# A change to a kernel

A Trainium2 kernel in raw Bass. Each change is traced through the code before it is run; then its result is given, and at the end why.

## The inputs

From the reference program:

~~~python
D_MODEL = 1024
BATCH = 1
SEQ = 256
DEPTH = 2
D_FF = 2816
D_MIX = D_MODEL
POOL_CH = D_MIX // 2
POOL_WINDOWS = (2, 4, 8, 16)
POOL_GROUPS = len(POOL_WINDOWS)
POOL_GC = POOL_CH // POOL_GROUPS
CONV_CH = D_MIX - POOL_CH
CONV_WIDTH = 31
AB_IN = POOL_CH + 2 * CONV_CH
SGU_CH = D_MIX
SGU_HEADS = 8
SGU_HC = SGU_CH // SGU_HEADS
CHUNK = 128
N_EVEN = (DEPTH + 1) // 2
N_ODD = DEPTH // 2
EPS = 1e-6
kernel_name = "hybrid_pool_conv_sgu_macaron"
_drawn_inputs = setup_inputs
def setup_inputs(seed: int = 0) -> dict:
    key = jax.random.key(seed)
    ks = iter(jax.random.split(key, 32))
    def nrm(shape, scale):
        return jax.random.normal(next(ks), shape, jnp.float32) * scale
    def gain(shape):
        return 1.0 + nrm(shape, 0.05)
    return {
        "x": nrm((BATCH, SEQ, D_MODEL), 1.0),
        "ffn1_norm": gain((DEPTH, D_MODEL)),
        "ffn1_w_in": nrm((DEPTH, D_MODEL, 2 * D_FF), D_MODEL ** -0.5),
        "ffn1_w_out": nrm((DEPTH, D_FF, D_MODEL), D_FF ** -0.5),
        "mix_norm": gain((DEPTH, D_MODEL)),
        "ffn2_norm": gain((DEPTH, D_MODEL)),
        "ffn2_w_in": nrm((DEPTH, D_MODEL, 2 * D_FF), D_MODEL ** -0.5),
        "ffn2_w_out": nrm((DEPTH, D_FF, D_MODEL), D_FF ** -0.5),
        "ab_w_in": nrm((N_EVEN, D_MODEL, AB_IN), D_MODEL ** -0.5),
        "pool_w": nrm((N_EVEN, POOL_GROUPS, POOL_GC, POOL_GC), POOL_GC ** -0.5),
        "pool_b": nrm((N_EVEN, POOL_GROUPS, POOL_GC), 0.02),
        "pool_scale": 0.5 + nrm((N_EVEN, POOL_CH), 0.05),
        "conv_w": nrm((N_EVEN, CONV_WIDTH, CONV_CH), CONV_WIDTH ** -0.5),
        "conv_b": nrm((N_EVEN, CONV_CH), 0.02),
        "conv_ln_g": gain((N_EVEN, CONV_CH)),
        "conv_ln_b": nrm((N_EVEN, CONV_CH), 0.02),
        "ab_w_out": nrm((N_EVEN, D_MIX, D_MODEL), D_MIX ** -0.5),
        "sgu_w_in": nrm((N_ODD, D_MODEL, 2 * SGU_CH), D_MODEL ** -0.5),
        "sgu_ln_g": gain((N_ODD, SGU_CH)),
        "sgu_ln_b": nrm((N_ODD, SGU_CH), 0.02),
        "sgu_w": nrm((N_ODD, SGU_HEADS, CHUNK, CHUNK), CHUNK ** -0.5),
        "sgu_b": 1.0 + nrm((N_ODD, SGU_HEADS, CHUNK), 0.05),
        "sgu_w_out": nrm((N_ODD, SGU_CH, D_MODEL), SGU_CH ** -0.5),
        "final_norm": gain((D_MODEL,)),
    }
def setup_inputs(seed=0):
    import zlib
    import numpy as np
    out = dict(_drawn_inputs(seed))
    spreads = {}
    factors = {'pool_b': 7.805,
     'conv_b': 3.172,
     'conv_ln_b': 6.462,
     'sgu_ln_g': 3.727,
     'sgu_ln_b': 8.0,
     'sgu_b': 3.485}
    for name, (base, spread) in spreads.items():
        noise = np.random.default_rng([zlib.crc32(name.encode()), seed]).standard_normal(out[name].shape)
        drawn = base * np.exp(spread * noise) if base else spread * noise
        out[name] = __import__('jax').numpy.asarray(drawn.astype(out[name].dtype))
    for name, factor in factors.items():
        out[name] = (out[name] * factor).astype(out[name].dtype)
    return out
~~~

## The kernel

This version passes the check below. Parts that the changes do not touch are left out, as marked.

~~~python
from contextlib import ExitStack
import concourse.bass as bass
from concourse import mybir
ALU = mybir.AluOpType
ACT = mybir.ActivationFunctionType
F32 = mybir.dt.float32
F32R = mybir.dt.float32r
I32 = mybir.dt.int32
P = 128
EPS = 1e-6
POOL_WINDOWS = (2, 4, 8, 16)
WARM_UP = 4
SLAB = 2048
WIDTH = 256
WIDE = 512
RAW = 3
RING = 6
def at(count, per, i):
    return count if i is None else i * per + count
def hybrid_trunk(nc, x, ffn1_norm, ffn1_w_in, ffn1_w_out, mix_norm, ffn2_norm, ffn2_w_in, ffn2_w_out,
                 ab_w_in, pool_w, pool_b, pool_scale, conv_w, conv_b, conv_ln_g, conv_ln_b, ab_w_out,
                 sgu_w_in, sgu_ln_g, sgu_ln_b, sgu_w, sgu_b, sgu_w_out, final_norm, out):
    _, T, D = x.shape
    TT = T // P
    KD = D // P
    FF = ffn1_w_out.shape[1]
    STEPS = FF // WIDTH
    POOL_CH = pool_scale.shape[1]
    CONV_CH = conv_b.shape[1]
    TAPS = conv_w.shape[1]
    CT = CONV_CH // P
    G = len(POOL_WINDOWS)
    HEADS = sgu_w.shape[1]
    HALF = D // 2
    assert TT == 2 and KD * WIDTH == SLAB and 2 * D == SLAB and STEPS == 11
    assert ffn1_norm.shape[0] == 2 and POOL_CH == G * P and CT == 4 and HEADS == 8 and G == 4
    FFN_SLABS, MIX0_SLABS, MIX1_SLABS = 3 * STEPS, 10, 12
    stages = [("ffn", ffn1_w_in[0], ffn1_w_out[0], ffn1_norm[0]), ("mix0", None, None, mix_norm[0]),
              ("ffn", ffn2_w_in[0], ffn2_w_out[0], ffn2_norm[0]),
              ("ffn", ffn1_w_in[1], ffn1_w_out[1], ffn1_norm[1]), ("mix1", None, None, mix_norm[1]),
              ("ffn", ffn2_w_in[1], ffn2_w_out[1], ffn2_norm[1])]
    gains = [s[3] for s in stages] + [final_norm]
    slabs_of = {"ffn": FFN_SLABS, "mix0": MIX0_SLABS, "mix1": MIX1_SLABS}
    banks_of = {"ffn": STEPS, "mix0": 4, "mix1": 4}
    units_of = {"ffn": STEPS, "mix0": 2, "mix1": 2}
    gated_of = {"ffn": 2 * STEPS, "mix0": 2, "mix1": 0}
    base, fill0, ffn0, unit0, gated0 = [0], [0], [0], [0], [0]
    for kind, *_ in stages:
        base.append(base[-1] + slabs_of[kind])
        fill0.append(fill0[-1] + banks_of[kind])
        ffn0.append(ffn0[-1] + (STEPS if kind == "ffn" else 0))
        unit0.append(unit0[-1] + units_of[kind])
        gated0.append(gated0[-1] + gated_of[kind])
    TOTAL = base[-1]
    order = []
    for k, (kind, *_) in enumerate(stages):
        order += [("norm", k, t, h) for t in range(TT) for h in ((0, 1) if k else (1,))]
        if kind == "mix0":
# ... lines 59 to 66 left out
    with ExitStack() as ctx:
        def sb(name, shape, dt=F32):
            return ctx.enter_context(nc.sbuf_tensor(name, shape, dt))
        def sem(name):
            return ctx.enter_context(nc.semaphore(name))
# ... lines 72 to 75 left out
        xs = sb("xs", [P, TT, D])
# ... lines 77 to 99 left out
        ROOTS = 2 * (len(stages) + 1) + 2
        CONSTS = 11
        ga = ctx.enter_context(nc.psum_tensor("ga", [P, 2, T], F32))
        ub = ctx.enter_context(nc.psum_tensor("ub", [P, 2, T], F32))
        row = [b[:, :, :].rearrange("p a b -> p (a b)") for b in (ga, ub)]
        acc = [[ctx.enter_context(nc.psum_tensor(f"acc{t}{h}", [P, HALF], F32)) for h in range(2)]
               for t in range(TT)]
        tp = [ctx.enter_context(nc.psum_tensor(f"tp{b}", [P, 512], F32)) for b in range(2)]
        LEAD = TAPS - 1
        o = 0
        def space(n, rows=P):
            nonlocal o
            o += n
            assert o <= scratch.shape[1]
            return scratch[0:rows, o - n:o]
# ... lines 115 to 127 left out
        EARLY, PE_TAPS, SEEDS = 10, 21, 8
        PAIRS = (TAPS - SEEDS - 1) // 2
# ... lines 130 to 142 left out
        DIAGS = 2 * KD
        gain_rows = xs[0:KD, 1, HALF:HALF + P]
        def gain_count(k):
            return 16 * (k // 2 + k % 2)
        TURNS = STEPS - 1
        Q = 32
        blocks = xs[:, 0, 0:WIDE].rearrange("p (b c t j) -> p b c t j", b=4, c=2, t=TT)
        block_rows = xs[:, 0, 0:WIDE].rearrange("p (b f) -> p b f", b=4)
        turn_rows = xs[:, 1, 0:WIDE].rearrange("p (a f) -> p a f", a=4)
        turn = xs[:, 1, 0:WIDE].rearrange("p (a m j) -> p m a j", a=4, m=2 * TT)
        def by_quarters(tile, slot):
            return tile[:, 2 * slot:2 * slot + 2, :].rearrange("p c (t a j) -> p (c t) a j", t=TT, a=4)
        def tap_diag(m):
            m %= DIAGS
            if m < 2:
                return spare[:, m * P:(m + 1) * P]
            return (xs if m < KD else gain)[:, 1, m % KD * P:(m % KD + 1) * P]
# ... lines 160 to 185 left out
        gated = sem("gated")
        blocks_ready = sem("blocks_ready")
        turn_landed = sem("turn_landed")
        hidden_full = sem("hidden_full")
        ga_free = sem("ga_free")
# ... lines 191 to 198 left out
        ms_ready = sem("ms_ready")
# ... lines 200 to 231 left out
        def _(sp):
            def load(n, dst, src, i=None):
                if n >= RAW or i is not None:
                    sp.wait_ge(lo_split, at(n - RAW + 1, RING, i))
                for a in range(2):
                    sp.dma_start(dst(raw[:, n % RAW, :])[a], src[a]).then_inc(raw_landed[n % RAW], 16)
            def whole(slab, width):
                both = slab.rearrange("p (c n) -> p c n", n=width)
                k = SLAB // width // 2
                return both[:, 0:k], both[:, k:2 * k]
            def load_in(n, w, o, i=None):
                src = in_view(w)[:, :, o:o + WIDTH]
                load(n, lambda slab: whole(slab, WIDTH), (src[:, 0:KD // 2], src[:, KD // 2:]), i)
            def load_out(n, w, c, i=None):
                src = out_view(w)[:, c, :]
                load(n, lambda slab: whole(slab, D), (src[:, 0:1], src[:, 1:2]), i)
            def load_rows(n, w, half, o, i=None):
                src = in_view(w)[:, 4 * half:4 * half + 4]
                def columns(slab):
                    both = slab.rearrange("p (c n) -> p c n", n=WIDE)
                    return both[:, :, 0:WIDTH], both[:, :, WIDTH:]
                load(n, columns, [src[:, :, c] for c in o], i)
            def gain_load(k):
                if k >= 3:
                    sp.wait_ge(xs_ready, 4 * (k - 2))
                if k == 3:
                    sp.wait_ge(slab_used, base[2])
                sp.dma_start(gain[:, k % 2, :], gains[k].rearrange("(a d) -> a d", a=1).broadcast_to([P, D]))\
                    .then_inc(gain_landed[k % 2], 16)
            def in_view(w):
                return w.rearrange("(c p) n -> p c n", p=P)
            def out_view(w):
                return w.rearrange("(c p) n -> p c n", p=P)
            def pair(o, other, i=None):
                if i is None:
                    return slice(o, o + WIDTH), slice(o + other, o + other + WIDTH)
                return bass.ds(i * (2 * WIDTH) + o, WIDTH), bass.ds(i * (2 * WIDTH) + (o + other), WIDTH)
            def load_x(t, h):
                c = slice(h * HALF, (h + 1) * HALF)
                sp.dma_start(xres[:, t, c], x[0, t * P:(t + 1) * P, c]).then_inc(x_landed[t][h], 16)
            def load_quarters(n, w, half, o):
                src = in_view(w)[:, 4 * half:4 * half + 4]
                slab = raw[:, n, :].rearrange("p (c n) -> p c n", n=WIDE)
                for a, landed in ((0, early_landed[n]), (2, raw_landed[n])):
                    for j, c in enumerate(o):
                        sp.dma_start(slab[:, a:a + 2, j * WIDTH:(j + 1) * WIDTH], src[:, a:a + 2, c])\
                            .then_inc(landed, 16)
            for k, (kind, w_in, w_out, _) in enumerate(stages):
                b = base[k]
                if kind == "ffn":
                    if k == 0:
                        load_x(0, 0)
                        load_quarters(0, w_in, 0, pair(0, FF))
                        load_x(1, 0)
                        load_x(0, 1)
                        load_x(1, 1)
                        load_quarters(1, w_in, 1, pair(0, FF))
                    else:
                        load_rows(b, w_in, 0, pair(0, FF))
                        load_rows(b + 1, w_in, 1, pair(0, FF))
                    def turn(i, run):
                        for j in range(2):
                            n, s = b + 2 + 3 * j, 1 + j
                            for a in range(2):
                                load_rows(n + a, w_in, a, pair(s * WIDTH, FF, i), run)
                            load_out(n + 2, w_out, bass.ds(i * 4 + 2 * (s - 1), 2), run)
                    turn(0, None)
                    if k == 0:
                        sp.dma_start(pw, pool_w[0].rearrange("g c d -> c g d")).then_inc(mix0_landed, 16)
                        sp.dma_start(tap_rows, conv_w[0]).then_inc(mix0_landed, 16)
                        rows = [pool_b[0], pool_scale[0].rearrange("(c p) -> c p", p=P),
                                conv_b[0].rearrange("(c p) -> c p", p=P),
                                conv_ln_g[0].rearrange("(c p) -> c p", p=P),
                                conv_ln_b[0].rearrange("(c p) -> c p", p=P)]
                        for r, src in enumerate(rows):
                            sp.dma_start(col_rows[r * CT:(r + 1) * CT, :], src).then_inc(mix0_landed, 16)
                    with sp.Fori(1, (STEPS - 3) // 2) as i:
                        turn(i, i)
                    if k == 2:
                        sp.wait_ge(slab_used, base[2])
                        sp.dma_start(ln_g, sgu_ln_g[0].rearrange("(a d) -> a d", a=1).broadcast_to([P, D]))\
                            .then_inc(mix1_landed, 16)
                        sp.dma_start(ln_b, sgu_ln_b[0].rearrange("(a d) -> a d", a=1).broadcast_to([P, D]))\
                            .then_inc(mix1_landed, 16)
                        sp.dma_start(scratch[:, 4096:4096 + HEADS * P],
                                     sgu_b[0].rearrange("(a h) s -> a (h s)", a=1).broadcast_to([P, HEADS * P]))\
                            .then_inc(mix1_landed, 16)
                    n = b + 2 + 3 * (STEPS - 3)
                    for s in (STEPS - 2, STEPS - 1):
                        for a in range(2):
                            load_rows(n + a, w_in, a, pair(s * WIDTH, FF))
                        n += 2
                    for s in range(STEPS - 3, STEPS):
                        load_out(n, w_out, slice(2 * s, 2 * s + 2))
                        n += 1
                elif kind == "mix0":
                    gate, a = POOL_CH + CONV_CH, POOL_CH
                    for j in range(2):
                        load_rows(b + j, ab_w_in[0], j, pair(gate, a - gate))
                    for j, c in enumerate((gate + WIDTH, a + WIDTH)):
                        load_in(b + 2 + j, ab_w_in[0], c)
                    for j in range(2):
                        load_rows(b + 4 + j, ab_w_in[0], j, pair(0, WIDTH))
                    for j in range(4):
                        load_out(b + 6 + j, ab_w_out[0], slice(2 * j, 2 * j + 2))
                else:
                    for j in range(2):
                        for a in range(2):
                            load_rows(b + 2 * j + a, sgu_w_in[0], a, pair(D + j * WIDE, WIDTH))
                    for j in range(4):
                        load_in(b + 4 + j, sgu_w_in[0], j * WIDTH)
                    sp.wait_ge(slab_used, b)
                    sp.dma_start(spatial_w, sgu_w[0].rearrange("h s t -> s h t"))\
                        .then_inc(spatial_landed, 16)
                    for j in range(4):
                        load_out(b + 8 + j, sgu_w_out[0], slice(2 * j, 2 * j + 2))
                gain_load(k + 1)
            for t in range(TT):
                for h in range(2):
                    sp.wait_ge(scaled[h], t + 1)
                    sp.dma_start(out[0, t * P:(t + 1) * P, h * HALF:(h + 1) * HALF],
                                 xs[:, t, h * HALF:(h + 1) * HALF]).then_inc(out_landed, 16)
            sp.wait_ge(out_landed, 16 * 2 * TT)
        @block.gpsimd
        def _(pool):
# ... lines 357 to 361 left out
            pool.affine_select(out=ident[:, :], in_=ident[:, :], compare_op=ALU.not_equal, fill=1.0,
                               base=0, pattern=[[-1, P]], channel_multiplier=1).then_inc(consts, 1)
            for g, w in enumerate(POOL_WINDOWS):
                pool.memset(window[:, g, :, :], 1.0 / w).then_inc(consts, 1)
            pool.memset(conv_in[:, :, 0:LEAD], 0.0).then_inc(consts, 1)
            pool.iota(cnt_i[:, :], pattern=[[1, 16]], base=1, channel_multiplier=0).then_inc(consts, 1)
            def windows():
                pool.wait_ge(share_done, G + 2)
                n = 0
                for lo, hi in ((0, 2), (2, 3)):
                    part = window[:, :, lo:hi, :].rearrange("p g b t -> p g (b t)")
                    pool.affine_select(out=part, in_=part, compare_op=ALU.is_ge, fill=0.0, base=0,
                                       pattern=[[0, G], [1, (hi - lo) * P]], channel_multiplier=-1)\
                        .then_inc(pool_step, 1)
                    n += 1
                pool.wait_ge(pool_step, n)
                for lo, hi in ((0, 2), (2, 3)):
                    for g, w in enumerate(POOL_WINDOWS):
                        part = window[:, g, lo:hi, :].rearrange("p b t -> p (b t)")
                        pool.affine_select(out=part, in_=part, compare_op=ALU.is_ge, fill=0.0, base=w - 1,
                                           pattern=[[-1, (hi - lo) * P]], channel_multiplier=1)\
                            .then_inc(pool_step, 1)
# ... lines 384 to 391 left out
            def root(lo, hi):
                nonlocal seen
                seen += 1
                pool.wait_ge(eps_ready, seen)
                pool.tensor_tensor(rstd[:, lo:hi], ms_eps[:, lo:hi], minus_half[:, lo:hi], ALU.pow)\
                    .then_inc(rstd_ready, 1)
            for k in range(len(stages) + 1):
                for t in range(TT):
                    root(t, t + 1)
                if k == 0:
                    windows()
                kind = stages[k][0] if k < len(stages) else None
                if kind == "mix0":
                    def low_part(n):
                        pool.wait_ge(lo_split, n)
                        pool.wait_ge(hi_split, n + 1)
                        pool.tensor_tensor(w_lo[:, n % RING, :], raw[:, n % RAW, :],
                                           w_hi[:, n % RING, :].bitcast(F32), ALU.subtract).then_inc(lo_split, 1)
                    for n in (5, 6, 7):
                        low_part(base[k] + n)
                    pool.wait_ge(conv_step, tap_done[CT - 1])
                    for n in range(PAIRS):
                        pool.wait_ge(product_ready, 2 * n + 3)
                        if n:
                            pool.wait_ge(added, n)
                        pool.tensor_tensor(pair_sums, pair_sums, products[n % len(products)], ALU.add)\
                            .then_inc(added, 1)
                    pool.wait_ge(added, PAIRS)
                    pool.tensor_tensor(y[:, CT - 1, :], pair_sums[:, 0, :], pair_sums[:, 1, :], ALU.add)\
                        .then_inc(added, 1)
                    low_part(base[k] + 8)
                    root(0, TT)
                if kind == "mix1":
                    pool.wait_ge(spatial_landed, 16)
                    pool.affine_select(out=spatial_w, in_=spatial_w, compare_op=ALU.is_ge, fill=0.0, base=0,
                                       pattern=[[0, HEADS], [-1, P]], channel_multiplier=1)\
                        .then_inc(mask_ready, 1)
                    root(0, TT)
        @block.scalar
        def _(act):
# ... lines 432 to 435 left out
            def split(n, i=None):
                act.wait_ge(raw_landed[n % RAW], at(32 * (n // RAW + 1), 32 * RING // RAW, i))
                if n >= RING:
                    act.wait_ge(slab_used, at(n - RING + 1, RING, i))
                act.activation(w_hi[:, n % RING, :], raw[:, n % RAW, :], ACT.Copy).then_inc(hi_split, 1)
            def split_to(n):
                nonlocal nxt
                while nxt <= min(n, TOTAL - 1):
                    split(nxt)
                    nxt += 1
            def norm(k, t):
                for h in range(2):
                    act.wait_ge(x_ready, 4 * (k - 1) + 2 * t + h + 1)
                    act.activation(xs[:, t, h * HALF:(h + 1) * HALF], xres[:, t, h * HALF:(h + 1) * HALF],
                                   ACT.Square, scale=float(D) ** -0.5,
                                   accum_out=ms[:, t, h:h + 1]).then_inc(ms_ready, 1)
                for h in range(2):
                    n = small[("norm", k, t, h)]
                    act.wait_ge(small_full, n + 1)
                    act.activation(xn_hi[:, 4 * h:4 * h + 4, t * P:(t + 1) * P],
                                   tp[n % 2][:, :].rearrange("p (c t) -> p c t", c=4), ACT.Copy)\
                        .then_inc(xn_hi_ready, 1)
            def piece(n, lo, hi, landed):
                act.wait_ge(landed, 32)
                act.activation(w_hi[:, n, lo:hi], raw[:, n, lo:hi], ACT.Copy)\
                    .then_inc(hi_split if hi == SLAB else hi_piece, 1)
            def square(t, h):
                act.wait_ge(x_landed[t][h], 16)
                c = slice(h * HALF, (h + 1) * HALF)
                act.activation(xs[:, t, c], xres[:, t, c], ACT.Square, scale=float(D) ** -0.5,
                               accum_out=ms[:, t, h:h + 1]).then_inc(ms_ready, 1)
            def chunk_hi(c, t, bank, a):
                return act.activation(xn_hi[:, c, t * P:(t + 1) * P], bank[:, a * P:(a + 1) * P], ACT.Copy,
                                      scale=gain_cols[:, c:c + 1])
            def pair_hi(t, p):
                act.wait_ge(pair_full, 2 * t + p + 1)
                chunk_hi(2 * p, t, acc[t][p], 0)
                chunk_hi(2 * p + 1, t, acc[t][p], 1).then_inc(first_hi, 1)
            def second_hi(t):
                n = small[("norm", 0, t, 1)]
                act.wait_ge(small_full, n + 1)
                for a in range(3):
                    chunk_hi(4 + a, t, tp[n % 2], a)
                chunk_hi(7, t, tp[n % 2], 3).then_inc(first_hi, 1)
# ... lines 480 to 504 left out
            def final(t):
                last = len(stages)
                for h in range(2):
                    act.wait_ge(x_ready, 4 * (last - 1) + 2 * t + h + 1)
                    c, o = slice(h * HALF, (h + 1) * HALF), (2 * t + h) * HALF
                    act.activation(scratch[:, o:o + HALF], xres[:, t, c], ACT.Square, scale=float(D) ** -0.5,
                                   accum_out=ms[:, t, h:h + 1]).then_inc(ms_ready, 1)
                act.wait_ge(gained, 2 * t + 2)
                act.wait_ge(rstd_ready, ROOTS - 1 + t)
                act.activation(xs[:, t, HALF:], xs[:, t, HALF:], ACT.Copy, scale=rstd[:, t:t + 1])\
                    .then_inc(scaled[1], 1)
            def gate(n, f, func, i=None, per=2):
                act.wait_ge(slab_used, at(n + 1, RING, i))
                if f:
                    act.wait_ge(ub_free, at(f, per, i))
                act.activation(sgh[:, 0, :, :], ga[:, :, :], func).then_inc(ga_free, 1)
            def gate_rows(t, n, r, f, func, i=None, per=2, scaled=False):
                if t == 0:
                    act.wait_ge(first_rows, at(r + 1, per, i))
                else:
                    act.wait_ge(slab_used, at(n + 2, RING, i))
                if f:
                    act.wait_ge((ga_free, ub_free)[t], at(f, per, i))
                if scaled:
                    if n == 0:
                        act.wait_ge(rstd_ready, t + 1)
                    act.activation(sgh[:, 0, t, :], row[t][:, 0:WIDTH], func, scale=rstd[:, t:t + 1])\
                        .then_inc(gated, 1)
                else:
                    act.activation(sgh[:, 0, t, :], row[t][:, 0:WIDTH], func).then_inc(gated, 1)
            def to_turn(d, i=None):
                act.wait_ge(blocks_ready, at(2 * d, 2 * TT, i))
                for a in range(4):
                    act.dma_start(turn_rows[:, a, :], block_rows[Q * a:Q * (a + 1)]).then_inc(turn_landed, 16)
            def hidden_hi(slot, d, i=None):
                act.wait_ge(turn_landed, at(64 * d, 128, i))
                act.activation(by_quarters(act_hi, slot), turn, ACT.Copy).then_inc(h_hi_done, 1)
            def last_hi(count):
                act.wait_ge(hidden_full, count)
                act.activation(act_hi[:, 4:6, :], tp[0][:, :].rearrange("p (j t) -> p j t", j=2),
                               ACT.Copy).then_inc(h_hi_done, 1)
            for k, (kind, *_) in enumerate(stages):
                b, f = base[k], fill0[k]
                if k == 0:
                    opening()
                else:
                    norm(k, 0)
                    split_to(b)
                    norm(k, 1)
                    split_to(b + (1 if kind == "ffn" else 3))
                r, e = unit0[k], ffn0[k]
                if kind == "ffn":
                    late = k == 0
                    if k:
                        gate_rows(0, b, r, f, ACT.Silu)
                        split_to(b + 3)
                        gate_rows(1, b, r, f, ACT.Silu)
                    split_to(b + 4)
                    d = e // STEPS * TURNS
                    to_turn(d + 1)
                    split_to(b + 5)
                    with act.Fori(0, (STEPS - 3) // 2) as i:
                        for j in range(2):
                            n, s = b + 2 + 3 * j, 1 + j
                            hidden_hi(j, d + s, i)
                            split(n + 4, i)
                            gate_rows(0, n, r + s, f + s, ACT.Silu, i, scaled=late)
                            gate_rows(1, n, r + s, f + s, ACT.Silu, i, scaled=late)
                            split(n + 5, i)
                            to_turn(d + s + 1, i)
                            split(n + 6, i)
                    nxt += 3 * (STEPS - 3)
                    n = b + 2 + 3 * (STEPS - 3)
                    for s in (STEPS - 2, STEPS - 1):
                        hidden_hi((s - 1) % 2, d + s)
                        split_to(n + 5)
                        gate_rows(0, n, r + s, f + s, ACT.Silu, scaled=late)
                        gate_rows(1, n, r + s, f + s, ACT.Silu, scaled=late)
                        if s == STEPS - 1:
                            last_hi(e // STEPS + 1)
                        else:
                            split_to(n + 6)
                            to_turn(d + TURNS)
                        split_to(n + 7)
                        n += 2
                elif kind == "mix0":
                    gate_rows(0, b, r, f, ACT.Sigmoid)
                    gate_rows(1, b, r, f, ACT.Sigmoid)
                    split_to(b + 4)
                    n = small[("hidden", k)]
                    act.wait_ge(small_full, n + 1)
                    act.wait_ge(consts, CONSTS)
                    act.activation(conv_in[:, 0:2, LEAD:], tp[n % 2][:, :].rearrange("p (j t) -> p j t", j=2),
                                   ACT.Copy).then_inc(small_free, 1)
                    split_to(b + 5)
                    def build_taps(lo, hi):
                        for m in range(lo, hi):
                            if m >= DIAGS:
                                act.wait_ge(tap_used, m - DIAGS + 1)
                            c, q = pe_taps[m]
                            act.activation(tap_diag(m), ident[:, :], ACT.Copy, scale=taps[:, c, q:q + 1])\
                                .then_inc(tap_built, 1)
                    def multiply(lo, hi):
                        for m in range(lo, hi):
                            n, a = (m - 1) // 2, (m - 1) % 2
                            if n >= len(products) and a == 0:
                                act.wait_ge(added, n - len(products) + 1)
                            to = products[n % len(products)][:, a, :] if m else pair_sums[:, 1, :]
                            q = SEEDS + m
                            act.activation(to, conv_in[:, CT - 1, q:q + T], ACT.Copy,
                                           scale=taps[:, CT - 1, q:q + 1]).then_inc(product_ready, 1)
                    def rows_out(t):
                        if t == 0:
                            act.wait_ge(first_rows, r + 2)
                        else:
                            act.wait_ge(slab_used, b + 6)
                        act.activation(u[:, t, :], row[t], ACT.Copy).then_inc((ga_free, ub_free)[t], 1)
                    def pooled_out(j):
                        n = small[("pooled", j)]
                        act.wait_ge(small_full, n + 1)
                        act.activation(pooled[:, 2 * j:2 * j + 2, :],
                                       tp[n % 2][:, :].rearrange("p (g t) -> p g t", g=2), ACT.Copy)\
                            .then_inc(small_free, 1)
                    def pool_out(j):
                        n = small[("pool", j)]
                        act.wait_ge(small_full, n + 1)
                        for a, done in ((0, mixed_ready), (1, small_free)):
                            g = 2 * j + a
                            act.activation(mixed[:, g, :], tp[n % 2][:, a * T:(a + 1) * T], ACT.Identity,
                                           bias=pool_bias[:, g:g + 1], scale=cols[:, 1, g:g + 1]).then_inc(done, 1)
                        act.wait_ge(mixed_ready, j + 1)
                        act.wait_ge(small_free, n + 1)
                        act.activation(act_hi[:, 2 * j:2 * j + 2, :], mixed[:, 2 * j:2 * j + 2, :], ACT.Copy)\
                            .then_inc(mix_hi, 1)
# ... lines 639 to 705 left out
        def _(dve):
# ... lines 707 to 710 left out
            def split(n, i=None):
                dve.wait_ge(hi_split, at(n + 1, RING, i))
                dve.tensor_tensor(w_lo[:, n % RING, :], raw[:, n % RAW, :], w_hi[:, n % RING, :].bitcast(F32),
                                  ALU.subtract).then_inc(lo_split, 1)
            def split_to(n):
                nonlocal nxt
                while nxt <= min(n, TOTAL - 1):
                    split(nxt)
                    nxt += 1
            def own(instruction):
                nonlocal steps
                steps += 1
                instruction.then_inc(dve_step, 1)
                return steps
            def root_wait(value):
                nonlocal roots
                roots += 1
                value.then_inc(eps_ready, 1)
                dve.wait_ge(rstd_ready, roots)
            def norm(k, t):
                scale = 0.5 if stages[k - 1][0] == "ffn" else 1.0
                if t == 0:
                    dve.wait_ge(first_out, k)
                else:
                    dve.wait_ge(slab_used, base[k])
                for h in range(2):
                    xh = xres[:, t, h * HALF:(h + 1) * HALF]
# ... lines 738 to 755 left out
            def final(t):
                last = len(stages)
                if t == 0:
                    dve.wait_ge(first_out, last)
                for h in range(2):
                    if t == 1:
                        if h == 0:
                            dve.wait_ge(half_out, 1)
                        else:
                            dve.wait_ge(slab_used, base[last])
                    xh = xres[:, t, h * HALF:(h + 1) * HALF]
                    dve.scalar_tensor_tensor(out=xh, in0=acc[t][h][:, :], scalar=0.5, in1=xh,
# ... lines 768 to 780 left out
            def piece(n, lo, hi, count):
                if hi == SLAB:
                    dve.wait_ge(hi_split, count)
                else:
                    dve.wait_ge(hi_piece, count)
                dve.tensor_tensor(w_lo[:, n, lo:hi], raw[:, n, lo:hi], w_hi[:, n, lo:hi].bitcast(F32),
                                  ALU.subtract).then_inc(lo_split if hi == SLAB else lo_piece, 1)
            def chunk_lo(c, t, bank, a):
                tok = slice(t * P, (t + 1) * P)
                return dve.scalar_tensor_tensor(out=xn_lo[:, c, tok], in0=bank[:, a * P:(a + 1) * P],
                                                scalar=gain_cols[:, c:c + 1], in1=xn_hi[:, c, tok].bitcast(F32),
                                                op0=ALU.mult, op1=ALU.subtract)
            def pair_lo(t, p):
                dve.wait_ge(first_hi, 2 * t + p + 1)
                chunk_lo(2 * p, t, acc[t][p], 0)
                chunk_lo(2 * p + 1, t, acc[t][p], 1).then_inc(first_lo, 1)
            def second_lo(t):
                n = small[("norm", 0, t, 1)]
                dve.wait_ge(first_hi, 5 + t)
                for a in range(3):
                    chunk_lo(4 + a, t, tp[n % 2], a)
                chunk_lo(7, t, tp[n % 2], 3).then_inc(small_free, 1)
            def mean_eps(t, squares):
                nonlocal roots
                roots += 1
                dve.wait_ge(ms_ready, squares)
                dve.tensor_scalar(ms_eps[:, t:t + 1], ms[:, t, 0:1], ms[:, t, 1:2], EPS, ALU.add, ALU.add)\
                    .then_inc(eps_ready, 1)
# ... lines 809 to 834 left out
            def product(n, f, out):
                dve.wait_ge(slab_used, n + 1)
                dve.wait_ge(ga_free, f + 1)
                dve.tensor_tensor(out, ub[:, :, :], sgh[:, 0, :, :], ALU.mult).then_inc(ub_free, 1)
            def product_rows(t, g, turned=0, i=None, scaled=False):
                if turned and t == 0:
                    dve.wait_ge(hidden_full, turned)
                dve.wait_ge(gated, at(g + t + 1, 4, i))
                if scaled:
                    if g == 0:
                        dve.wait_ge(rstd_ready, t + 1)
                    dve.scalar_tensor_tensor(out=sgh[:, 1, t, :], in0=row[t][:, WIDTH:WIDE],
                                             scalar=rstd[:, t:t + 1], in1=sgh[:, 0, t, :], op0=ALU.mult,
                                             op1=ALU.mult).then_inc((ga_free, ub_free)[t], 1)
                else:
                    dve.tensor_tensor(sgh[:, 1, t, :], row[t][:, WIDTH:WIDE], sgh[:, 0, t, :], ALU.mult)\
                        .then_inc((ga_free, ub_free)[t], 1)
            def to_blocks(t, f, i=None):
                dve.wait_ge((ga_free, ub_free)[t], at(f + 1, 2, i))
                dve.transpose(blocks[:, :, :, t, :].rearrange("p b c j -> p c b j"),
                              sgh[:, 1, t, :].rearrange("p (c i b) -> p c b i", c=2, b=4))\
                    .then_inc(blocks_ready, 1)
            def hidden_lo(slot, e, i=None):
                dve.wait_ge(h_hi_done, at(e + 1, 2, i))
                dve.tensor_tensor(by_quarters(act_lo, slot), turn, by_quarters(act_hi, slot).bitcast(F32),
                                  ALU.subtract).then_inc(h_done, 1)
            def last_lo(e):
                dve.wait_ge(h_hi_done, e + 1)
                dve.tensor_tensor(act_lo[:, 4:6, :], tp[0][:, :].rearrange("p (j t) -> p j t", j=2),
                                  act_hi[:, 4:6, :].bitcast(F32), ALU.subtract).then_inc(h_done, 1)
            def shares():
                dve.wait_ge(consts, CONSTS)
                for g, w in enumerate(POOL_WINDOWS):
                    dve.tensor_scalar(share[:, g, :], cnt_i[:, :], float(w), None, ALU.min)\
                        .then_inc(share_done, 1)
                dve.wait_ge(share_done, G)
                dve.reciprocal(share[:, :, :], share[:, :, :]).then_inc(share_done, 1)
                dve.wait_ge(share_done, G + 1)
                dve.tensor_copy(window[:, :, 0, 0:16], share[:, :, :]).then_inc(share_done, 1)
            for k, (kind, *_) in enumerate(stages):
                b, f, e = base[k], fill0[k], ffn0[k]
                if k == 0:
                    opening()
                else:
                    norm(k, 0)
                    split_to(b)
                    norm(k, 1)
                    split_to(b + (1 if kind == "ffn" else 3))
                g = gated0[k]
                if kind == "ffn":
# ... lines 885 to 1041 left out
        def _(pe):
            def three(dst, s_hi, s_lo, m_hi, m_lo, start, stop):
                pe.matmul(dst, s_hi, m_hi, start=start, stop=False)
                pe.matmul(dst, s_hi, m_lo, start=False, stop=False)
                return pe.matmul(dst, s_lo, m_hi, start=False, stop=stop)
            def slab_ready(n, i=None):
                pe.wait_ge(lo_split, at(n + 1, RING, i))
            def slab_in(n, bank, between=None):
                for j in range(2):
                    if between is not None and j == 1:
                        between()
                    for c in range(KD):
                        o = c * WIDTH + j * P
                        mm = three(bank[:, j, :], w_hi[:, n % RING, o:o + P], w_lo[:, n % RING, o:o + P],
                                   xn_hi[:, c, :], xn_lo[:, c, :], c == 0, c == KD - 1)
                return mm
            def rows_in(n, t, half, fresh=None, between=None):
                tok = slice(t * P, (t + 1) * P)
                if fresh is not None:
                    pe.wait_ge(small_free, fresh + half + 1)
                for a in range(4):
                    if between is not None and a in between:
                        between[a]()
                    c, o = 4 * half + a, slice(a * WIDE, (a + 1) * WIDE)
                    mm = three(row[t], xn_hi[:, c, tok], xn_lo[:, c, tok], w_hi[:, n % RING, o],
                               w_lo[:, n % RING, o], c == 0, c == KD - 1)
                return mm
            def slab_out(n, t, tile, start, stop, between=None, half=None, parts=(0, 1)):
                tok = slice(t * P, (t + 1) * P)
                for c in parts:
                    if between is not None and c == 1:
                        between()
                    for h in range(2):
                        o = slice(c * D + h * HALF, c * D + (h + 1) * HALF)
                        mm = three(acc[t][h][:, :], act_hi[:, tile + c, tok], act_lo[:, tile + c, tok],
                                   w_hi[:, n % RING, o], w_lo[:, n % RING, o], start and c == 0, stop and c == 1)
                        if half is not None and (c, h) == (1, 0):
                            mm.then_inc(half, 1)
                return mm
            def small_bank(name):
                n = small[name]
                if n >= 2:
                    pe.wait_ge(small_free, n - 1)
                return tp[n % 2]
            def transposes(k, t, halves=(0, 1)):
                for h in halves:
                    bank = small_bank(("norm", k, t, h))
                    if k:
                        pe.wait_ge(xs_ready, 4 * (k - 1) + 2 * t + h + 1)
                    else:
                        pe.wait_ge(x_landed[t][h], 16)
                    for c in range(4):
                        o = h * HALF + c * P
                        mm = pe.transpose(bank[:, c * P:(c + 1) * P], (xs if k else xres)[:, t, o:o + P],
                                          ident[:, :])
                    mm.then_inc(small_full, 1)
            def first_unit(k, f):
                b = base[k]
                fresh = [small[("norm", k, t, 0)] for t in range(TT)]
                late = {2: lambda: transposes(k, 1, (0,)), 3: lambda: transposes(k, 1, (1,))}
                pe.wait_ge(ga_free, f)
                slab_ready(b)
                rows_in(b, 0, 0, fresh[0])
                slab_ready(b + 1)
                rows_in(b + 1, 0, 1, fresh[0], late).then_inc(first_rows, 1)
                pe.wait_ge(ub_free, f)
                rows_in(b, 1, 0, fresh[1]).then_inc(slab_used, 1)
                rows_in(b + 1, 1, 1, fresh[1]).then_inc(slab_used, 1)
# ... lines 1110 to 1128 left out
            def first_pairs(t):
                pe.wait_ge(x_landed[t][0], 16)
                for p in range(2):
                    for a in range(2):
                        o = (2 * p + a) * P
                        mm = pe.transpose(acc[t][p][:, a * P:(a + 1) * P], xres[:, t, o:o + P], ident[:, :])
                    mm.then_inc(pair_full, 1)
            def opening_unit():
                chunk_rows(0, 0, 0, {2: lambda: first_pairs(1), 3: lambda: transposes(0, 0, (1,))})
                chunk_rows(0, 1, 0, {3: lambda: transposes(0, 1, (1,))})\
                    .then_inc(slab_used, 1)
                chunk_rows(1, 0, 1, {}).then_inc(first_rows, 1)
                chunk_rows(1, 1, 1, {}).then_inc(slab_used, 1)
            def unit(n, f, i=None):
                if n == 2 and i is None:
                    pe.wait_ge(lo_piece, 5)
                else:
                    slab_ready(n, i)
                pe.wait_ge(ga_free, at(f, 2, i))
                rows_in(n, 0, 0, between={2: lambda: slab_ready(2)} if n == 2 and i is None else None)
                pe.wait_ge(ub_free, at(f, 2, i))
                rows_in(n, 1, 0).then_inc(slab_used, 1)
                slab_ready(n + 1, i)
                rows_in(n + 1, 0, 1).then_inc(first_rows, 1)
                rows_in(n + 1, 1, 1).then_inc(slab_used, 1)
            def turned():
                for j in range(2):
                    for t in range(TT):
                        o = j * T + t * P
                        mm = pe.transpose(tp[0][:, o:o + P], sgh[:, 1, t, j * P:(j + 1) * P], ident[:, :])
                mm.then_inc(hidden_full, 1)
            def hidden(k, f):
                bank = small_bank(("hidden", k))
                pe.wait_ge(ub_free, f + 1)
                for j in range(2):
                    for t in range(TT):
                        o = j * T + t * P
                        mm = pe.transpose(bank[:, o:o + P], sgh[:, 1, t, j * P:(j + 1) * P], ident[:, :])
                mm.then_inc(small_full, 1)
            def open_bank(n, which, f, i=None, per=2):
                bank, free = ((ga, ga_free), (ub, ub_free))[which]
                slab_ready(n, i)
                pe.wait_ge(free, at(f, per, i))
                return bank
            def full_in(n, which, f, i=None, per=2):
                slab_in(n, open_bank(n, which, f, i, per)).then_inc(slab_used, 1)
# ... lines 1175 to 1192 left out
            def warm_up(count):
                for _ in range(count):
                    pe.matmul(ga[:, 0, 0:P], ones[:, :], avg[:, :], start=True, stop=True)
# ... lines 1196 to 1203 left out
            for k, (kind, *_) in enumerate(stages):
                b, f, e = base[k], fill0[k], ffn0[k]
                if kind == "ffn":
# ... lines 1207 to 1210 left out
                    def step_out(n, slot, done, start, i=None):
                        slab_ready(n, i)
                        pe.wait_ge(h_done, at(done, 2, i))
                        for t in range(TT):
                            mm = slab_out(n, t, 2 * slot, start, False)
                        mm.then_inc(slab_used, 1)
                    def step(j, start, i=None):
                        n = b + 2 + 3 * j
                        unit(n, f + 1 + j, i)
                        step_out(n + 2, j, e + 1 + j, start, i)
# ... lines 1221 to 1265 left out
                    def convolve(lo, hi):
                        for m in range(lo, hi):
                            c, q = pe_taps[m]
                            pe.wait_ge(tap_built, m + 1)
                            pe.matmul(ga[:, 0, :], tap_diag(m), conv_in[:, c, q:q + T], start=m == 0,
                                      stop=m == PE_TAPS - 1).then_inc(tap_used, 1)
# ... lines 1272 to 1298 left out
                    def mean(c):
                        return pe.matmul(ub[:, 0, :], avg[:, :], y[:, c, :], start=c == 0, stop=c == 2)
# ... lines 1301 to 1319 left out
                    def spread():
                        bank = small_bank("spread")
                        pe.wait_ge(rstd_ready, 2 * (k + 1) + 1)
                        for t in range(TT):
                            mm = pe.matmul(bank[:, t * P:(t + 1) * P], rstd[:, t:t + 1].broadcast_to([P, P]),
                                           ident[:, :], start=True, stop=True)
                        mm.then_inc(small_full, 1)
# ... lines 1327 to 1341 left out
                    def spatial(j):
                        bank = small_bank(("spatial", j))
                        pe.wait_ge(small_free, small[("spatial_w", 1)] + 1)
                        for a in range(2):
                            for t in range(TT):
                                h = 2 * j + a
                                pe.wait_ge(v_ready, t + 1)
                                o = (a * TT + t) * P
                                mm = pe.matmul(bank[:, o:o + P], xs[:, t, h * P:(h + 1) * P], spatial_wT[:, h, :],
                                               start=True, stop=True)
                        mm.then_inc(small_full, 1)
# ... lines 1353 to 1358 left out
_INS = ['x', 'ffn1_norm', 'ffn1_w_in', 'ffn1_w_out', 'mix_norm', 'ffn2_norm', 'ffn2_w_in', 'ffn2_w_out',
        'ab_w_in', 'pool_w', 'pool_b', 'pool_scale', 'conv_w', 'conv_b', 'conv_ln_g', 'conv_ln_b', 'ab_w_out',
        'sgu_w_in', 'sgu_ln_g', 'sgu_ln_b', 'sgu_w', 'sgu_b', 'sgu_w_out', 'final_norm']
_OUTS = [((1, 256, 1024), 'float32')]
def kernel(**inputs):
# ... lines 1364 to 1369 left out
    for name in _INS:
        a = _np.ascontiguousarray(inputs[name])
        arrays[f"in_{name}_dram"] = a
        args.append(nc.dram_tensor(f"in_{name}_dram", a.shape, _mybir.dt.from_np(a.dtype), kind="ExternalInput").ap())
    for i, (shape, dtype) in enumerate(_OUTS):
        dt = _mybir.dt.from_np(_np.dtype(dtype))
        args.append(nc.dram_tensor(f"out_{i}_dram", shape, dt, kind="ExternalOutput").ap())
# ... lines 1377 to 1381 left out
~~~

## The check

Each version is built for the chip and then run in the instruction-level simulator with its race detector on. The run must end, and the outputs must be finite and agree with the reference within bounds. A version can fail by a data race, a semaphore race, a deadlock, NaN or inf, wrong values, a read of memory that it has not written, or a refusal by the build. The simulator fills memory that was never written with NaN and refuses most reads of bytes that still belong to an earlier tile. The race detector takes semaphore waits and drains, with what follows from them, as order. Queue order serves between TensorE's matmuls and transposes, except in the row-tile case below; on another engine it does not order a compute instruction's write after an earlier compute instruction's read, whatever the distance. It also counts as data races, when nothing orders them, two engines on one PSUM bank and 32-partition quadrant, reads included; two matmuls from different row tiles of one tiling mode into one bank and quadrant; and two Pool instructions in which different Q7 cores both read or both write the same 16 partitions, the cores being counted from each operand's start partition. A wait on an engine's compute instruction covers its earlier compute instructions. Most reads of SBUF or PSUM bytes last written under another tensor's name are refused, padding included.

## Change 1, to the kernel above

~~~diff
--- before.py
+++ after.py
@@ -251,6 +251,10 @@
                     both = slab.rearrange("p (c n) -> p c n", n=WIDE)
                     return both[:, :, 0:WIDTH], both[:, :, WIDTH:]
                 load(n, columns, [src[:, :, c] for c in o], i)
+            def to_turn(d, i=None):
+                sp.wait_ge(blocks_ready, at(2 * d, 2 * TT, i))
+                for a in range(4):
+                    sp.dma_start(turn_rows[:, a, :], block_rows[Q * a:Q * (a + 1)]).then_inc(turn_landed, 16)
             def gain_load(k):
                 if k >= 3:
                     sp.wait_ge(xs_ready, 4 * (k - 2))
@@ -277,7 +281,8 @@
                         sp.dma_start(slab[:, a:a + 2, j * WIDTH:(j + 1) * WIDTH], src[:, a:a + 2, c])\
                             .then_inc(landed, 16)
             for k, (kind, w_in, w_out, _) in enumerate(stages):
-                b = base[k]
+                b, d = base[k], ffn0[k] // STEPS * TURNS
+                after = k > 0 and stages[k - 1][0] == "ffn"
                 if kind == "ffn":
                     if k == 0:
                         load_x(0, 0)
@@ -288,12 +293,16 @@
                         load_quarters(1, w_in, 1, pair(0, FF))
                     else:
                         load_rows(b, w_in, 0, pair(0, FF))
+                        if after:
+                            to_turn(d)
                         load_rows(b + 1, w_in, 1, pair(0, FF))
                     def turn(i, run):
                         for j in range(2):
                             n, s = b + 2 + 3 * j, 1 + j
                             for a in range(2):
                                 load_rows(n + a, w_in, a, pair(s * WIDTH, FF, i), run)
+                            if j or run is not None:
+                                to_turn(d + s - 1, run)
                             load_out(n + 2, w_out, bass.ds(i * 4 + 2 * (s - 1), 2), run)
                     turn(0, None)
                     if k == 0:
@@ -317,16 +326,24 @@
                                      sgu_b[0].rearrange("(a h) s -> a (h s)", a=1).broadcast_to([P, HEADS * P]))\
                             .then_inc(mix1_landed, 16)
                     n = b + 2 + 3 * (STEPS - 3)
-                    for s in (STEPS - 2, STEPS - 1):
-                        for a in range(2):
-                            load_rows(n + a, w_in, a, pair(s * WIDTH, FF))
-                        n += 2
+                    for a in range(2):
+                        load_rows(n + a, w_in, a, pair((STEPS - 2) * WIDTH, FF))
+                    to_turn(d + STEPS - 3)
+                    for a in range(2):
+                        load_rows(n + 2 + a, w_in, a, pair((STEPS - 1) * WIDTH, FF))
+                    n += 4
                     for s in range(STEPS - 3, STEPS):
+                        if s == STEPS - 2:
+                            to_turn(d + STEPS - 2)
                         load_out(n, w_out, slice(2 * s, 2 * s + 2))
                         n += 1
+                    if k + 1 == len(stages):
+                        to_turn(d + TURNS)
                 elif kind == "mix0":
                     gate, a = POOL_CH + CONV_CH, POOL_CH
                     for j in range(2):
+                        if j:
+                            to_turn(d)
                         load_rows(b + j, ab_w_in[0], j, pair(gate, a - gate))
                     for j, c in enumerate((gate + WIDTH, a + WIDTH)):
                         load_in(b + 2 + j, ab_w_in[0], c)
@@ -337,6 +354,8 @@
                 else:
                     for j in range(2):
                         for a in range(2):
+                            if (j, a) == (0, 1):
+                                to_turn(d)
                             load_rows(b + 2 * j + a, sgu_w_in[0], a, pair(D + j * WIDE, WIDTH))
                     for j in range(4):
                         load_in(b + 4 + j, sgu_w_in[0], j * WIDTH)
@@ -532,10 +551,6 @@
                         .then_inc(gated, 1)
                 else:
                     act.activation(sgh[:, 0, t, :], row[t][:, 0:WIDTH], func).then_inc(gated, 1)
-            def to_turn(d, i=None):
-                act.wait_ge(blocks_ready, at(2 * d, 2 * TT, i))
-                for a in range(4):
-                    act.dma_start(turn_rows[:, a, :], block_rows[Q * a:Q * (a + 1)]).then_inc(turn_landed, 16)
             def hidden_hi(slot, d, i=None):
                 act.wait_ge(turn_landed, at(64 * d, 128, i))
                 act.activation(by_quarters(act_hi, slot), turn, ACT.Copy).then_inc(h_hi_done, 1)
@@ -559,9 +574,7 @@
                         gate_rows(0, b, r, f, ACT.Silu)
                         split_to(b + 3)
                         gate_rows(1, b, r, f, ACT.Silu)
-                    split_to(b + 4)
                     d = e // STEPS * TURNS
-                    to_turn(d + 1)
                     split_to(b + 5)
                     with act.Fori(0, (STEPS - 3) // 2) as i:
                         for j in range(2):
@@ -571,7 +584,6 @@
                             gate_rows(0, n, r + s, f + s, ACT.Silu, i, scaled=late)
                             gate_rows(1, n, r + s, f + s, ACT.Silu, i, scaled=late)
                             split(n + 5, i)
-                            to_turn(d + s + 1, i)
                             split(n + 6, i)
                     nxt += 3 * (STEPS - 3)
                     n = b + 2 + 3 * (STEPS - 3)
@@ -582,9 +594,6 @@
                         gate_rows(1, n, r + s, f + s, ACT.Silu, scaled=late)
                         if s == STEPS - 1:
                             last_hi(e // STEPS + 1)
-                        else:
-                            split_to(n + 6)
-                            to_turn(d + TURNS)
                         split_to(n + 7)
                         n += 2
                 elif kind == "mix0":
~~~

### Trace

1. Hunks in order.
 - SP gains `to_turn`: a wait on `blocks_ready`, then four DMAs `block_rows` -> `turn_rows` on `turn_landed`.
 - The SP stage loop computes `d` and `after`.
 - An ffn stage after another ffn stage calls `to_turn(d)` between slabs b and b+1. `turn` calls `to_turn(d + s - 1, run)` before `load_out`, except in its very first trip.
 - The ffn tail is unrolled with `to_turn(d+8)`, `to_turn(d+9)` and, in the last stage, `to_turn(d+10)`.
 - mix0 and mix1 call `to_turn(d)` before slab b+1.
 - Act loses `to_turn`, its three calls, `split_to(b + 4)` and `split_to(n + 6)`.

2. Is every turn issued once, in order? `ffn0` is 0,11,11,22,33,33,44, so `d` by stage is 0,10,10,20,30,30. In stage 0, `turn(0, None)` issues only j=1: `to_turn(1)`. The loop runs i=1..3 with `at(2*d, 4, i)`: j=0 waits 2(d+0)+4i, j=1 waits 2(d+1)+4i. That gives turns 2,3 / 4,5 / 6,7. The tail gives 8 and 9. mix0 has d=10 and issues turn 10. Stage 2 issues 11..19 and stage 3 (`after` true) issues 20; stage 3 issues 21..29 and mix1 issues 30; stage 5 issues 31..39 and then `to_turn(40)`. Stages 2 and 5 follow mixers, so `after` is false. Exactly forty turns, in rising order.

3. Do the loads keep their numbering? Tail n = b+26: slabs b+26, b+27 take step 9, b+28, b+29 (`n + 2 + a`) take step 10, and n += 4 gives b+30 for the outputs of steps 8, 9, 10. The same slabs and columns as before.

4. Can an SP wait in front of loads block the blocks it waits for? Step s has slabs n, n+1 and output n+2. Before load n+2, SP waits for the blocks of step s-2. On Act, the split of slab n+2 is the `split(n+5)` of step s-1, which sits after `hidden_hi(d+s-1)`, the consumer of that very turn. In the old order this turn was therefore produced before slab n+2 was split, so the blocks cannot need it. At the tail, `to_turn(d+8)` precedes load b+28, and Act splits b+28 after `hidden_hi(d+8)`. `to_turn(d+9)` precedes load b+31, split after `hidden_hi(d+9)`. `to_turn(d+10)` precedes b+34, split after `hidden_hi(d+10)`. This direction holds no cycle.

5. The other direction: can Act stand at `hidden_hi` while SP cannot reach that turn? For turn 1 of a stage, SP first loads b+5 and b+6. The latter waits `lo_split` >= b+4, meaning slab b+3 is low-split. Act has split through b+5 before the loop. For a middle turn d+s, SP must pass load n+4 (n the slab of step s), needing slab n+1 low-split. Act has already split through n+3 by the end of step s-1, and raw n+3 landing itself needed `lo_split` >= n+1, so slab n is finished. Slab n+1 is the first split of Act's step s-1 body, a whole turn earlier.

6. The DVE loop body that performs that low split is left out. `hidden_lo` and `split` definitions are printed, and the printed stage openings of Act and DVE run in the same order. Nothing shown places slab n+1's low split behind `hidden_lo` of turn d+s. This stays the weakest point.

7. Turn d+9: SP first loads b+30, needing slab b+27 low-split; Act's step 8 split it first (b+23+4). Turn d+10 between stages: SP first loads b+33, needing `lo_split` >= b+31. Act's `split_to(n + 7)` at step 9 is n=b+26, hence b+33, and it stands before `hidden_hi(1, d+10)` in both versions. That load was always required by then. In stage 5, b+33 equals TOTAL; Act stops at b+32, and SP issues turn 40 right after load b+32. The match is exact.

8. SP also meets `gain_load(k+1)` before turn d+10. For k=2 it waits `xs_ready` 4 and `slab_used` base[2]; for k=3, `xs_ready` 8. The `xs_ready` counts come from norms of earlier stages, `slab_used` base[2] from PE's use of the slabs of stages 0 and 1, and all are met. For k=5, `gain_load(6)` follows turn 40, so the turn is not held by it. The mix1 preloads wait on base[2], long past.

9. Does the DMA write of `turn_rows` race with readers of the previous turn? Readers are Act `hidden_hi` and DVE `hidden_lo`. `hidden_lo` waits `h_hi_done`, covering the Act read. Among the old Act waits before its DMA, `blocks_ready` covers the DVE read, and SP waits the same values. So the chain does not depend on the issuing engine.

10. The stage's first turn overwrites `xs[:, 1, 0:512]`, which Act's Square wrote and, after stage 0, PE transposed. The second `to_blocks` follows `product_rows(1)`, which waits `gated`; Act's gate there waits `slab_used` b+2, so PE's transposes are behind it, and earlier Act writes are covered by `gated`.

11. Does DVE overwrite `blocks` while the DMA reads? The chain is DMA -> `turn_landed` -> `hidden_hi` -> `h_hi_done` -> `hidden_lo`, then the next `to_blocks`. It is unchanged. The Trainium skill's DMA page says only the full semaphore count shows the data landed; `hidden_hi` waits 64 per turn, the total of four DMAs.

12. May increments of two turns mix on `turn_landed`? Turn d+s+1 waits blocks made after `hidden_lo(d+s)`, itself after Act's wait on turn d+s. One turn is in flight, and only SP now increments it.

13. What did Act lose with its `blocks_ready` waits? Its rewrite of `sgh[:, 0, t]` still waits `(ga_free, ub_free)[t]`, raised by the product that reads it. `act_hi` writes still follow `turn_landed`, which carries the old order through SP. The w_hi slots keep `slab_used`. The removed `split_to` calls are absorbed by `split_to(b + 5)` and `split_to(n + 7)`, so `nxt` ends alike.

14. Legality: plain SBUF-to-SBUF copies between 32-partition groups, dim 0 as partition, no cast. The Trainium skill's DMA page places plain transfers on SP or ACT alike. `turn_rows` and `block_rows` are outer names; the local `turn` function hides neither.

15. The riskiest new access is the SP turn behind loads that wait `lo_split`. It is closed for turn d+10 by `split_to(n + 7)` before `hidden_hi`, and for the middle turns by Act's split order, with only the unseen DVE body open. A pass is expected; a deadlock there is the remaining alternative.

Verdict before the run: it passes the check (chance of passing: 85 in 100).

### Result

The version passed the check. It also gave the right result on a Trainium2 chip.

## Why change 1 passed

A near version failed with a data race:

~~~text
RaceCondition: Single-core race (core 0)
WRITE(xs) without proper synchronization with prior op WRITE(xs) which is Activation instruction #12, but this WRITE is only synchronized with Activation instructions through #11. The current op is SDMA packets on HWDGE queue of SP (qSPDynamicHW) engines 0,1,2,3,4,5,6,7,8,9,10,11,12,13,14,15 (#16 on engine 0).
Prior Instruction I-1002 : ACT Activation wait:S[x_landed10]>=16 out=[dt.float32@xs_set+1024:[[2048, 128], [1, 512]], dt.float32@ms_set+2:[[4, 128], [1, 1]]] in=[dt.float32@xres_set+1024:[[2048, 128], [1, 512]], 0, 0.03125, 0] func=ActivationFunctionType.Square  update:S[ms_ready]++1
[cut]
~~~

From that version to this one:

~~~diff
--- before.py
+++ after.py
@@ -302,5 +302,5 @@
                             for a in range(2):
                                 load_rows(n + a, w_in, a, pair(s * WIDTH, FF, i), run)
-                            if j or i is not None:
+                            if j or run is not None:
                                 to_turn(d + s - 1, run)
                             load_out(n + 2, w_out, bass.ds(i * 4 + 2 * (s - 1), 2), run)
~~~

The easiest place to break is the first call of `turn` in each ffn stage, `turn(0, None)`. There the loop variable is the integer 0 and only `run` is None. With `if j or run is not None:` the j=0 trip issues no turn and j=1 issues `to_turn(d + 1)`, so each of the forty turns is issued once.

The near version tested `i is not None`, which is true for 0. Stage 0 then ran `to_turn(0)`, whose wait is `blocks_ready` at 0, met at once. Its DMAs write `turn_rows`, which is `xs[:, 1, 0:WIDE]`. The message names that clash: the ACT Square waiting on `x_landed10` writes 512 elements at `xs_set+1024`, which is `xs[:, 1, 0:512]`, and the SP write is ordered only through Activation #11, not #12. The preceding `load` of slab 3 waits only for `lo_split` 1, the likely source of the order through #11. Later stages would also have repeated turn d and added 64 to `turn_landed` (not run).

The rule is the code's own: a wait for 0 orders nothing. For real turns, `to_turn` waits for two `blocks_ready` increments each, so the buffer's previous users come first.

The trace in hindsight. The forecast was right. Step 2 decided it: "stage 0, `turn(0, None)` issues only j=1", followed by the count of forty turns in rising order.

Step 14 is false in "between 32-partition groups": each copy reads 32 partitions of 4 × 128 elements and writes `turn_rows[:, a, :]`, 128 partitions of 128 elements; 16,384 on both sides.

Step 6 left the DVE loop body open. The pass shows no deadlock there on this run. Steps 9, 11 and 12 also leaned on that unseen body for `hidden_lo` coming before the next `to_blocks`, and step 10 on the left-out `opening` for stage 0. The pass settles these orders for the checker. The slab counts in steps 3 to 7 recount correctly.

To carry over. When DMA issue moves to another queue's loop with a peeled first trip, evaluate the guard with the actual arguments (0 is not None) and check that every issued transfer into a buffer with earlier users is ordered after the last of them; a wait for 0 orders nothing.
